# A change to a kernel

A Trainium2 kernel in raw Bass. Each change is traced through the code before it is run; then its result is given, and at the end why.

## The inputs

From the reference program:

~~~python
D_MODEL = 1024
BATCH = 1
SEQ = 256
DEPTH = 1
MIX_WIDTH = D_MODEL
HEAD_DIM = 64
ATTN_WIDTH = MIX_WIDTH // 2
GMLP_WIDTH = MIX_WIDTH - ATTN_WIDTH
N_ATTN_HEADS = ATTN_WIDTH // HEAD_DIM
N_GMLP_HEADS = GMLP_WIDTH // HEAD_DIM
GMLP_HEAD_DIM = GMLP_WIDTH // N_GMLP_HEADS
IN_PROJ_WIDTH = 3 * ATTN_WIDTH + 2 * GMLP_WIDTH
MOBA_BLOCK = 256
MOBA_TOPK = 3
Q_CHUNK = 32
GMLP_CHUNK = 128
D_FF = 2816
ROPE_THETA = 10000.0
NORM_EPS = 1e-6
N_MOD = 9
NEG_INF = -1e30
_first_inputs = first_inputs
_narrow_inputs = first_inputs
DEPTH_2 = 2
GRID_W = 64
CTX_LEN = 256
RMS_EPS = 1e-6
GN_EPS = 1e-6
NA_HEADS = 8
NA_HEAD_DIM = 64
NA_WIDTH = NA_HEADS * NA_HEAD_DIM
WIN_R = 8
WIN_C = 16
HY_WIDTH = D_MODEL - NA_WIDTH
HY_BANDS = 8
HY_EMB = 1 + 2 * HY_BANDS
HY_ORDER = 64
HY_TARGET = 1e-2
HY_FAST_PCT = 0.3
HY_SLOW_PCT = 1.5
EVEN_IN = 3 * NA_WIDTH + 3 * HY_WIDTH
EVEN_CAT = NA_WIDTH + HY_WIDTH
RET_HEADS = 4
RET_KEY_DIM = D_MODEL // RET_HEADS
RET_VAL_DIM = 2 * RET_KEY_DIM
def setup_inputs(seed=0):
    out = dict(first_inputs(seed))
    for name, value in second_inputs(seed + 1).items():
        if name != "x":
            out[name + "_2"] = value
    return out
def setup_inputs(seed=0):
    import zlib
    import numpy as np
    out = dict(_drawn_inputs(seed))
    spreads = {}
    factors = {'gmlp_ln_g': 3.032,
     'gmlp_ln_b': 2.913,
     'ctx_2': 24.954,
     'c_ctx_2': 15.047,
     'b_mod_2': 8.0,
     'norm_gain_2': 8.0,
     'na_q_gain_2': 64.0,
     'na_k_gain_2': 64.0,
     'na_rpb_2': 64.0,
     'hy_conv_b_2': 8.0,
     'hy_fw1_2': 8.0,
     'hy_fb1_2': 8.0,
     'hy_fw2_2': 7.957,
     'hy_fb2_2': 8.0,
     'hy_fw3_2': 7.97,
     'hy_fb3_2': 8.0,
     'hy_fw4_2': 7.992,
     'hy_freq_2': 8.0,
     'ret_logit_f_2': 43.832,
     'ret_logit_b_2': 43.352,
     'ret_in_2': 6.721,
     'ret_out_2': 6.771}
    for name, (base, spread) in spreads.items():
        noise = np.random.default_rng([zlib.crc32(name.encode()), seed]).standard_normal(out[name].shape)
        drawn = base * np.exp(spread * noise) if base else spread * noise
        out[name] = jnp.asarray(drawn.astype(out[name].dtype))
    for name, factor in factors.items():
        out[name] = (out[name] * factor).astype(out[name].dtype)
    return out
~~~

## The kernel

This version passes the check below. Parts that the changes do not touch are left out, as marked.

~~~python
from contextlib import ExitStack
import numpy as np
import concourse.bass as bass
from concourse import mybir
P = 128
D = 1024
SEQ = 256
N_FF = 2816
KD = D // P
KF = N_FF // P
EPS = 1e-6
F32 = mybir.dt.float32
# ... lines 13 to 16 left out
BLK = 2048
DBLK = 11 * P
CREDIT = 2
HEADS = 8
NEG = -1e30
ROUND = 12582912.0
VEC = {}
# ... lines 24 to 28 left out
    VEC[_n] = _at
# ... lines 30 to 42 left out
BASE, INFO = {}, {}
# ... lines 44 to 46 left out
    INFO[_n] = (_m, _b, _t)
    _at += _b
# ... lines 49 to 56 stand in the diff
ADA_BASE = {}
_at = ADA_FIRST
# ... lines 59 to 62 left out
NORMS = {}
# ... lines 64 to 66 left out
    NORMS[_n] = (_r, _c, _k)
# ... lines 68 to 99 left out
def y_before(name):
    r, base, _ = NORMS[name]
# ... lines 102 to 104 left out
SUMMED_NORMS = list(SUMMED.values())
# ... lines 106 to 116 left out
def two_blocks(nc, x_t, ctx_t, vec, w_t, w_d, w_ada, emb_t, fw1, fw23, fw4, window, dft, rope1, sgu_w, sgu_b,
               causal, na_bias, rope2, dist, consts, out_t):
    at = [nc.sbuf_usable_end - nc.sbuf_bytes_remaining]
    at[0] = (at[0] + 63) // 64 * 64
    end = nc.sbuf_usable_end
    def sb(name, shape, dt=F32):
        size = int(np.prod(shape[1:])) * 4
        t = nc.alloc_sbuf_tensor_at(name, shape, dt, offset=at[0])
        at[0] += (size + 31) // 32 * 32
        assert at[0] <= end, (name, at[0], end)
        return t
    X = sb("X", [P, KD, 512])
    small = sb("small", [P, 64])
    cact = sb("cact", [P, 32])
    at[0] += 128
    y_at = at[0]
    Yh = sb("Yh", [P, 4096], F32R)
    YhB = nc.alloc_sbuf_tensor_at("YhB", [P, 4096], F32R, offset=y_at - 64)
    V = sb("V", [P, NVEC])
    MOD = sb("MOD", [P, 216, 2])
    at[0] += 192
    yl_at = at[0]
    Yl = sb("Yl", [P, 4096], F32R)
    YlB = nc.alloc_sbuf_tensor_at("YlB", [P, 4096], F32R, offset=yl_at - 64)
    raw = sb("raw", [P, 2, BLK])
    whi = sb("whi", [P, 2, BLK], F32R)
    wlo = sb("wlo", [P, 2, BLK], F32R)
    ada = sb("ada", [P, 2, KD * P])
    ones = sb("ones", [P, P])
    ident = sb("ident", [P, P])
    TMP = sb("TMP", [P, 2, 512])
    SUM = TMP[:, 0, :]
    SQ = sb("SQ", [P, 2, 512])
    RS = sb("RS", [P, 512])
    at[0] = (at[0] + 64 - 128 + 255) // 256 * 256 + 128
    region = at[0]
# ... lines 153 to 162 left out
    FA = sb("FA", [64, 256]); FK = sb("FK", [64, 256]); FS = sb("FS", [64, 3, 256])
    WIN = sb("WIN", [P, 2, 512]); HN = sb("HN", [P, 2, 1024]); CS = sb("CS", [P, 1024])
    HF = nc.alloc_sbuf_tensor_at("HF", [P, 8, 512], F32, offset=y_at - 64)[:, :, 256:512]
    DF0 = nc.alloc_sbuf_tensor_at("DF0", [P, 8, 512], F32, offset=yl_at - 64)[:, 2:6, 256:512]
# ... lines 167 to 180 stand in the diff
    SW = sb("SW", [P, 8, P]); SBI = sb("SBI", [P, 4, P]); MG = sb("MG", [P, 8, 256]); VG = sb("VG", [P, 2, 512])
    ROT = sb("ROT", [P, 2, 256])
    S1 = sb("S1", [P, 2, 384]); P1 = sb("P1", [P, 2, 384]); PT1 = sb("PT1", [P, 2, 384])
    keys_of = (slice(0, 128), slice(128, 384))
# ... lines 185 to 193 left out
    at[0] = region - 64
# ... lines 195 to 208 left out
    def out_lo(kt):
        at = 512 * (kt // 4) + 256
# ... lines 211 to 217 left out
    Yh8, Yl8, YhB8, YlB8 = rhs_t(Yh), rhs_t(Yl), rhs_t(YhB), rhs_t(YlB)
    def row_view(name):
        return (YhB8, YlB8) if name in SHORT_ROWS else (Yh8, Yl8)
    def inner_of(name):
        return (HhB, HlB) if INFO[name][2] == 256 else (Hh, Hl)
    def vcol(name, i=0, rows=P):
        return V[0:rows, VEC[name] + i:VEC[name] + i + 1]
    def mod(which, n, chunk, stream):
        return MOD[:, 72 * which + 8 * n + chunk, stream:stream + 1]
# ... lines 227 to 232 left out
    sem = Sems()
    with ExitStack() as ctx:
        pg = [ps("pg0", [P, 2, 512]), ps("pg1", [P, 2, 512])]
        px = [ps(f"px{i}", [P, 2, 512]) for i in range(2)]
# ... lines 237 to 249 left out
        def norm_bank(name):
            return px[0] if name == "b1_0" else pg[0]
        def spectrum_bank(g):
            return (pg[0][:, 1, :], px[0][:, 0, :], px[0][:, 1, :], pg[1][:, 1, :])[g]
        def root_bank(name):
            return px[0][:, 1, :] if name == "b1_0" else pg[1][:, 0, :]
# ... lines 256 to 266 left out
        def _(sp):
            def unit(step, n):
                sp.wait_ge(sem["ada_used"], step + (n - 2 + CREDIT + 1))
                sp.dma_start(ada[:, n % 2, :], w_ada[bass.ds(step + n, 1), :, :].rearrange("a p n -> (a p) n"))\
# ... lines 271 to 278 stand in the diff
                for b, (kind, x) in enumerate(B1_IN):
                    n = base + b
                    sp.wait_ge(sem["lo_ready"], n - 2 + CREDIT + 1)
                    sp.dma_start(raw[:, n % 2, :], w_t[first + B1_AT[kind] + x, :, :]).then_inc(sem[f"raw{n % 2}_in"], 16)
# ... lines 283 to 295 left out
                    sp.wait_ge(sem["lo_ready"], n - 2 + CREDIT + 1)
                    sp.dma_start(raw[:, n % 2, :], w_t[first + L0_AT[kind] + x, :, :]).then_inc(sem[f"raw{n % 2}_in"], 16)
                    if b == 1:
                        sp.wait_ge(sem["pe_block"], CREDIT + base)
                        sp.dma_start(BD[:], consts[:, 2, :]).then_inc(sem["mix_in"], 16)
                    if b == 3:
                        sp.wait_ge(sem["ada_used"], ADA_BASE["l0_in"] + CREDIT)
# ... lines 303 to 310 left out
                    sp.wait_ge(sem["lo_ready"], n - 2 + CREDIT + 1)
                    sp.dma_start(raw[:, n % 2, :], w_t[first + b, :, :]).then_inc(sem[f"raw{n % 2}_in"], 16)
                    if b == 1:
                        sp.wait_ge(sem["pe_block"], CREDIT + base)
# ... lines 315 to 317 left out
                        sp.wait_ge(sem["ada_used"], 216 + CREDIT)
                        sp.dma_start(DIST, dist).then_inc(sem["dist_in"], 16)
            def load(name):
# ... lines 321 to 329 left out
                mode, blocks, _ = INFO[name]
# ... lines 331 to 335 left out
                def weights(j, u):
                    sp.wait_ge(sem["lo_ready"], j * 2 + (base + u - 2 + CREDIT + 1))
                    sp.dma_start(raw[:, u % 2, 0:size], src[bass.ds(j * 2 + (first + u), 1), :, :].rearrange("a p n -> (a p) n"))\
                        .then_inc(sem[f"raw{u % 2}_in"], 16)
                def units(j, u):
                    for k in range(rate):
                        unit(j * 2 * rate, ADA_BASE[name] + u * rate + k)
                if not rate:
# ... lines 344 to 349 stand in the diff
                    with sp.Fori(0, blocks // 2 - 1) as j:
                        weights(j, 1)
                        units(j, 0)
                        weights(j, 2)
# ... lines 354 to 368 left out
        def _(pool):
            pool.memset(ones[:], 1.0).then_inc(sem["ones_ready"], 1)
            pool.sem_inc(sem["square_used"], CREDIT)
# ... lines 372 to 375 left out
                pool.wait_ge(sem["square_ready"], base + 1)
# ... lines 377 to 379 left out
                    pool.wait_ge(sem["square_ready"], base + c + 1)
                    pool.wait_ge(sem["square_used"], base + c + CREDIT)
                    pool.tensor_tensor(SUM[:, 0:tokens], SUM[:, 0:tokens], SQ[:, c % 2, 0:tokens], ALU.add)\
                        .then_inc(sem["square_used"], 1)
# ... lines 384 to 387 left out
                pool.wait_ge(sem["hi_ready"], n + 1)
                pool.wait_ge(sem["lo_ready"], n + CREDIT)
# ... lines 390 to 392 left out
                ins.then_inc(sem["lo_ready"], 1)
# ... lines 394 to 412 left out
            def ctx_squares(k):
                c = (k + 1) // 2
                if k == 0:
                    pool.wait_ge(sem["ctx_in"], 16)
                    ins = pool.tensor_tensor(ctx_sum, X[:, 0, 256:512], X[:, 0, 256:512], ALU.mult)
                else:
                    pool.wait_ge(sem["ctx_pool"], k)
                    if k % 2:
                        ins = pool.tensor_tensor(ctx_square, X[:, c, 256:512], X[:, c, 256:512], ALU.mult)
                    else:
                        ins = pool.tensor_tensor(ctx_sum, ctx_sum, ctx_square, ALU.add)
                ins.then_inc(sem["ctx_pool"], 1)
# ... lines 425 to 435 stand in the diff
                                   HN[:, :, 512:1024].rearrange("p a (b n) -> p a b n", n=256), op).then_inc(sem["pool_unit"], 1)
            hidden_lo("b1_gu1")
# ... lines 438 to 449 stand in the diff
            pool.affine_select(out=SW[:, :, :], in_=SW[:, :, :], pattern=[[0, HEADS], [1, P]], compare_op=ALU.is_ge, fill=0.0,
                               base=0, channel_multiplier=-1).then_inc(sem["sgu_w_ready"], 1)
            for n in range(BASE["b1_in"] + 3, BASE["b1_in"] + 12):
                block_lo(n)
# ... lines 454 to 468 left out
            pool.wait_ge(sem["pe_block"], CREDIT + base)
            bias_load(0)
            bias_load(1)
            pool.wait_ge(sem["lo_ready"], base + 2 + CREDIT)
# ... lines 473 to 502 left out
        def _(act):
# ... lines 504 to 518 left out
            def hi_static(n, size):
                act.wait_ge(sem[f"raw{n % 2}_in"], (n // 2 + 1) * 16)
                act.wait_ge(sem["pe_block"], n - 2 + CREDIT + 1)
                act.activation(whi[:, n % 2, 0:size], raw[:, n % 2, 0:size], ACT.Copy).then_inc(sem["hi_ready"], 1)
            def hi_loop(n, step, size):
                act.wait_ge(sem[f"raw{n % 2}_in"], step * 8 + (n // 2 + 1) * 16)
                act.wait_ge(sem["pe_block"], step + (n - 2 + CREDIT + 1))
                act.activation(whi[:, n % 2, 0:size], raw[:, n % 2, 0:size], ACT.Copy).then_inc(sem["hi_ready"], 1)
            def nothing(j, u):
                pass
            def gate_evac(name):
                tokens = INFO[name][2]
                ev = EVAC[name][1]
                def evac(j, u):
                    act.wait_ge(sem["pe_block"], j * 2 + (BASE[name] + u + CREDIT + 1))
                    act.wait_ge(sem["dve_evac"], j * 2 + (ev + u - 1))
                    act.activation(SQ[:, u, 0:tokens], pg[u][:, 0, 0:tokens], ACT.Silu).then_inc(sem["gate_ready"], 1)
                    act.wait_ge(sem["dve_evac"], j * 2 + (ev + u + 1))
                    act.activation(inner_of(name)[0][:, bass.ds(j * 2 + u, 1), 0:tokens], TMP[:, u:u + 1, 0:tokens], ACT.Copy)\
                        .then_inc(sem["h_hi"], 1)
# ... lines 539 to 545 stand in the diff
                if name == "b1_1":
                    keep_spectrum(0)
                    keep_spectrum(1)
                act.wait_ge(sem["square_used"], base + k + CREDIT)
# ... lines 550 to 560 stand in the diff
                    act.wait_ge(sem["scaled"], base + c + 1)
                    for s, cols in streams(tokens):
                        ins = act.activation(row_view(name)[0][:, c + post, cols], TMP[:, c % 2, cols], ACT.Identity, bias=shift(c, s)) \
                            if shift else act.activation(row_view(name)[0][:, c + post, cols], TMP[:, c % 2, cols], ACT.Copy)
                    ins.then_inc(sem["y_hi"], 1)
# ... lines 566 to 572 left out
                act.wait_ge(sem["square_used"], base + 6 + CREDIT)
# ... lines 574 to 581 left out
                        act.activation(SQ[:, 1, 256:512], X[:, 7, 256:512], ACT.Square).then_inc(sem["square_ready"], 1)
                    if c == 5:
                        act.wait_ge(sem["square_used"], base + k + CREDIT)
                        act.activation(small[:, 18:20], px[1][:, 1, 0:2], ACT.Sqrt, bias=small[:, 0:1], scale=1.0 / D)\
                            .then_inc(sem["rms_ready"], 1)
# ... lines 587 to 589 left out
                            act.wait_ge(sem["pe_block"], n - 2 + CREDIT + 1)
                        part = slice(512 * (c - 4), 512 * (c - 3))
                        ins = act.activation(whi[:, n % 2, part], raw[:, n % 2, part], ACT.Copy)
                ins.then_inc(sem["hi_ready"], 1)
            def rest_hi(name, shift, chunks):
                for c in chunks:
                    act.wait_ge(sem["scaled"], NORMS[name][1] + c + 1)
                    act.activation(row_view(name)[0][:, c, 256:512], TMP[:, c % 2, 256:512], ACT.Identity, bias=shift(c, 1)).then_inc(sem["y_hi"], 1)
            def squares(name):
                mode, _, tokens = INFO[name]
                _, base, _ = NORMS[SUMMED[name]]
                done = EVAC[name][1]
                def evac(j, u):
# ... lines 603 to 611 left out
                        act.wait_ge(sem["square_used"], m + (base + CREDIT))
                        act.activation(SQ[:, :, 0:tokens], X[:, bass.ds(m, 2), 0:tokens], ACT.Square).then_inc(sem["square_ready"], 2)
# ... lines 614 to 617 left out
                    act.wait_ge(sem["square_used"], m + (base - 1 + CREDIT))
                    ins = act.activation(SQ[:, v:v + 1, 0:tokens], X[:, bass.ds(m, 1), 0:tokens], ACT.Square)
                    if name == "b1_down2":
# ... lines 621 to 661 stand in the diff
                    .then_inc(sem["filter_done"], 1)
            def ctx_hi(evac):
# ... lines 664 to 678 left out
            def merged_norm():
                r, base, _ = NORMS["final"]
                second("l0_gu1")
                act.wait_ge(sem["square_used"], base + 8 + CREDIT)
                act.activation(small[:, 16:18], pg[1][:, 0, 0:2], ACT.Sqrt, bias=small[:, 0:1], scale=1.0 / D).then_inc(sem["rms_ready"], 1)
                act.wait_ge(sem["rms_inverse"], wide.index("final") + 1)
                act.activation(small[:, 18:20], small[:, 22:24], ACT.Sqrt, bias=small[:, 0:1], scale=1.0 / D).then_inc(sem["rms_ready"], 1)
                for c in range(8):
                    act.wait_ge(sem["scaled"], base + c + 1)
                    act.activation(Yh8[:, c, 0:256], TMP[:, c % 2, 0:256], ACT.Identity, bias=mod(1, 0, c, 0)).then_inc(sem["y_hi"], 1)
            def ffn(blockname, i, tokens):
                which = ("b1", "l0", "l1").index(blockname)
                if blockname + str(i) == "l00":
                    merged_norm()
# ... lines 693 to 702 stand in the diff
                ahead(name, 4, ctx_hi(after) if name == "b1_down2" else after, True)
            ffn("b1", 0, 256)
            norm("b1_1", lambda c: X[:, c, 0:256], 256, lambda c, s: mod(0, 3, c, s), 0, "b1_in")
# ... lines 706 to 709 left out
                act.activation(whi[:, n % 2, :], raw[:, n % 2, :], ACT.Copy).then_inc(sem["hi_ready"], 1)
# ... lines 711 to 721 left out
            def att_exp(h):
# ... lines 723 to 725 left out
                for qt in range(2):
                    at = 4 + 2 * (h % 2) + qt
# ... lines 728 to 741 left out
                    act.activation(SQ4[:, h // 2, :], MG[:, h // 2, :], ACT.Square).then_inc(sem["square_ready"], 1)
# ... lines 743 to 779 left out
                act.activation(TMP4[:, c, :], MG[:, 4 + c, :], ACT.Square).then_inc(sem["square_ready"], 1)
            act.preload_act_table(ACT.Sqrt)
            r, base, _ = NORMS["merge"]
            act.wait_ge(sem["square_used"], base + 8 + CREDIT)
            act.activation(small[:, 16:20], pg[1][:, 1, 0:4], ACT.Sqrt, bias=small[:, 0:1], scale=1.0 / 512)\
                .then_inc(sem["rms_ready"], 1)
            b1_next_hi(9)
            for c in range(8):
                act.wait_ge(sem["scaled"], base + c + 1)
# ... lines 789 to 798 left out
                act.activation(whi[:, n % 2, :], raw[:, n % 2, :], ACT.Copy).then_inc(sem["hi_ready"], 1)
# ... lines 800 to 909 left out
                act.wait_ge(sem["pe_block"], n + CREDIT + 1)
# ... lines 911 to 941 left out
        def _(pe):
            pe.sem_inc(sem["pe_block"], CREDIT)
            def three(out, w_hi, w_lo, y_hi, y_lo, first, last):
                pe.matmul(out, w_hi, y_hi, start=first, stop=False)
                pe.matmul(out, w_hi, y_lo, start=False, stop=False)
                return pe.matmul(out, w_lo, y_hi, start=False, stop=last)
            def spread(columns):
                for bank, col in columns:
                    for kt in range(8):
                        m = pe.matmul(px[bank][:, kt // 4, P * (kt % 4):P * (kt % 4) + P],
                                      cact[:, 4 * kt + col:4 * kt + col + 1].broadcast_to([P, P]), ident[:, :],
                                      start=True, stop=True)
                m.then_inc(sem["c_spread"], 1)
# ... lines 955 to 962 left out
                pe.wait_ge(sem["lo_ready"], n + CREDIT + 1)
# ... lines 964 to 966 left out
                last.then_inc(sem["pe_block"], 1)
                pe.wait_ge(sem["lo_ready"], n + CREDIT + 2)
# ... lines 969 to 978 left out
                last.then_inc(sem["pe_block"], 1)
            def lead_total(name):
                r, base, k = NORMS[name]
                pe.wait_ge(sem["square_used"], base + k - 1 + CREDIT)
                units_done = {"l0_1": ADA_BASE["l0_in"], "l1_0": 216}
                if name in units_done:
                    pe.wait_ge(sem["ada_used"], units_done[name] + CREDIT)
# ... lines 986 to 999 left out
                pe.wait_ge(sem["square_ready"], base + k)
                for t in range(2):
                    m = pe.matmul(px[1][:, 1, t:t + 1], SQ[:, 1, 256 + P * t:256 + P * t + P], ones[:, 0:1], start=False, stop=(t == 1))
                m.then_inc(sem["square_used"], 1)
            def rest_turn(name):
                pe.wait_ge(sem["rms_inverse"], wide.index(name) + 1)
                for t in range(2):
                    m = pe.matmul(px[0][:, 1, P * t:P * t + P], small[:, 22 + t:23 + t].broadcast_to([P, P]), ident[:, :], start=True, stop=True)
                m.then_inc(sem["rms_spread"], 1)
# ... lines 1009 to 1021 left out
                    last.then_inc(sem["pe_block"], 1)
# ... lines 1023 to 1027 left out
                pe.wait_ge(sem["lo_ready"], n + CREDIT + 1)
                part = lead_products(name, 0, n, False)
                pe.wait_ge(sem["dve_evac"], ebase)
                pe.wait_ge(sem["lo_ready"], n + CREDIT + 2)
# ... lines 1032 to 1038 left out
                    pe.wait_ge(sem["y_lo"], base + kt + 1)
                    for half in range(2):
                        last = part(kt, half, second)
                last.then_inc(sem["pe_block"], 1)
# ... lines 1043 to 1045 left out
                last.then_inc(sem["pe_block"], 1)
# ... lines 1047 to 1058 left out
                                pe.wait_ge(sem["lo_ready"], j * 4 + (base + 2 * v + half + CREDIT + 1))
# ... lines 1060 to 1124 left out
            def turn_back(name, tokens):
                pe.wait_ge(sem["rms_inverse"], wide.index(name) + 1)
                for t in range(tokens // P):
                    m = pe.matmul(root_bank(name)[:, P * t:P * t + P], small[:, 20 + t:21 + t].broadcast_to([P, P]), ident[:, :],
                                  start=True, stop=True)
                m.then_inc(sem["rms_spread"], 1)
# ... lines 1131 to 1141 left out
            def merged_start():
# ... lines 1143 to 1148 left out
                def total(squares, first):
# ... lines 1150 to 1162 left out
                for col in (22, 20):
                    for t in range(2):
                        at = P * t + (0 if col == 22 else 256)
# ... lines 1166 to 1182 left out
            def ffn(blockname, i, tokens):
# ... lines 1184 to 1188 left out
                if blockname + str(i) == "l10":
                    lead_blocks("l1_0", "l1_gu1")
# ... lines 1191 to 1230 stand in the diff
                for b in range(2):
                    for jt in range(2):
# ... lines 1233 to 1700 left out
        def _(dve):
            count = [0]
            def link(ins):
# ... lines 1704 to 1711 stand in the diff
            def lo_static(n, size):
                dve.wait_ge(sem["hi_ready"], n + 1)
                dve.tensor_tensor(wlo[:, n % 2, 0:size], raw[:, n % 2, 0:size], whi[:, n % 2, 0:size].bitcast(F32), ALU.subtract)\
                    .then_inc(sem["lo_ready"], 1)
            def lo_loop(n, step, size):
                dve.wait_ge(sem["hi_ready"], step + (n + 1))
                dve.tensor_tensor(wlo[:, n % 2, 0:size], raw[:, n % 2, 0:size], whi[:, n % 2, 0:size].bitcast(F32), ALU.subtract)\
                    .then_inc(sem["lo_ready"], 1)
# ... lines 1720 to 1731 stand in the diff
                dve.wait_ge(sem[f"ada{n % 2}_in"], step * 8 + 16 * ((n - ADA_FIRST) // 2 + 1))
                slot = 56 + 4 * (n % 2)
                total, part = small[:, slot:slot + streams], small[:, slot + 2:slot + 3]
# ... lines 1735 to 1749 left out
            def units(name, step, u):
                rate = ADA_RATE.get(name, 0)
                for k in range(rate):
                    unit(step * rate, ADA_BASE[name] + u * rate + k, 1 if ADA_BASE[name] < 72 else 2)
# ... lines 1754 to 1757 left out
            def gain(which, n):
# ... lines 1759 to 1761 left out
                scale = MOD[:, 72 * which + 24 * n + 8:72 * which + 24 * n + 16, 0:ns]
# ... lines 1763 to 1805 left out
            def resid_evac(name, which, n):
                mode, _, tokens = INFO[name]
# ... lines 1808 to 1814 left out
                def evac(j, u):
# ... lines 1816 to 1823 left out
                    else:
                        dve.wait_ge(sem["pe_block"], j * 2 + (base + u + CREDIT + 1))
                        add(j * 4 + 2 * u, u, 0)
                        add(j * 4 + 2 * u + 1, u, 1).then_inc(sem["dve_evac"], 1)
# ... lines 1828 to 1836 stand in the diff
                if yb:
                    dve.wait_ge(sem["y_lo"], yb)
                def lo(c):
                    dve.wait_ge(sem["y_hi"], yb + c + 1)
                    for s, cols in streams(tokens):
                        hi_part = row_view(name)[0][:, c + post, cols].bitcast(F32)
                        if shift:
                            ins = dve.scalar_tensor_tensor(row_view(name)[1][:, c + post, cols], TMP[:, c % 2, cols], shift(c, s), hi_part,
# ... lines 1845 to 1848 left out
                for c in range(k):
                    if c >= 2:
                        dve.wait_ge(sem["y_lo"], yb + c - 1)
                    for s, cols in streams(tokens):
                        ins = dve.scalar_tensor_tensor(TMP[:, c % 2, cols], chunks_of(c)[:, cols], gain(c, s), inverse[:, cols], ALU.mult, ALU.mult)
                    ins.then_inc(sem["scaled"], 1)
# ... lines 1855 to 1862 stand in the diff
                r, base, k = NORMS[name]
                down = LEAD[name]
# ... lines 1865 to 1937 left out
            def merged_norm():
                r, base, _ = NORMS["final"]
# ... lines 1940 to 1963 left out
                for c in range(8):
                    ins = dve.scalar_tensor_tensor(X[:, c, 0:256], X[:, c, 0:256], vcol("norm_final", c), RS[:, 0:256], ALU.mult, ALU.mult)
                link(ins)
                dve.wait_ge(sem["lo_ready"], BASE["l0_gu1"] + 2 + CREDIT)
            def ffn(blockname, i, which, tokens, k):
                if blockname + str(i) == "l00":
                    merged_norm()
                elif blockname + str(i) == "l10":
# ... lines 1972 to 1982 stand in the diff
                half_gate(which, 2 * i)
                name = f"{blockname}_down{i + 1}"
                after = resid_evac(name, which, 6 * i + 2)
                ahead(name, 4, ctx_y(after) if name == "b1_down2" else after, True)
            dve.wait_ge(sem["vec_in"], 16)
            two_pi = 2.0 * np.pi
# ... lines 1989 to 2024 stand in the diff
            def b1_keep_v(i):
                x, tt = B1_IN[i // 2][1], i % 2
# ... lines 2027 to 2039 left out
            def att_maximum(h):
                at = 4 + 2 * (h % 2)
# ... lines 2042 to 2048 left out
            def att_scale(h):
                at = 12 + 2 * (h % 2)
# ... lines 2051 to 2505 left out
~~~

## The check

Each version is built for the chip and then run in the instruction-level simulator with its race detector on. The run must end, and the outputs must be finite and agree with the reference within bounds. A version can fail by a data race, a semaphore race, a deadlock, NaN or inf, wrong values, a read of memory that it has not written, or a refusal by the build. The simulator fills memory that was never written with NaN and refuses most reads of bytes that still belong to an earlier tile.

## Change 1, to the kernel above

~~~diff
--- before.py
+++ after.py
@@ -49,8 +49,8 @@
 NBLOCKS = _at
 ORDER = [p[0] for p in PHASES]
 ADA_FIRST = 16
-POOL_UNITS = (9, 11, 12, 13)
-DVE_UNITS = (0, 1, 2, 3, 4, 5, 6, 7, 8, 10, 14, 15)
+POOL_UNITS = (1, 10, 3, 13, 5, 7)
+DVE_UNITS = (8, 0, 9, 2, 11, 12, 4, 14, 6, 15)
 ADA_RATE = {"b1_gu1": 1, "b1_down1": 1, "b1_gu2": 1, "l0_gu1": 2, "l0_down1": 1,
             "l0_gu2": 2, "l0_down2": 1}
 ADA_MORE = {"b1_in": 18, "l0_down1": 2}
@@ -167,14 +167,9 @@
     taps = nc.alloc_sbuf_tensor_at("HP", [P, 22, 512], F32, offset=region - 64)
     def HP(part):
         return taps[:, 14 + 4 * part:18 + 4 * part, 256:512]
-    at[0] = region + 43776
-    ADA0 = sb("ADA0", [P, 11, KD * P])
-    ADA1 = nc.alloc_sbuf_tensor_at("ADA1", [P, 4, KD * P], F32, offset=y_at)
-    ADA2 = nc.alloc_sbuf_tensor_at("ADA2", [P, KD * P], F32, offset=yl_at)
+    FIRST = sb("FIRST", [P, 15, KD * P])
     def first_unit(n):
-        if n < 11:
-            return ADA0[:, n, :]
-        return ADA1[:, n - 11, :] if n < 15 else ADA2[:, :]
+        return FIRST[:, n, :] if n < 15 else ada[:, 1, :]
     over()
     QK1 = sb("QK1", [P, 8, 256]); VN1 = sb("VN1", [P, 2, 512]); GU = sb("GU", [P, 8, 256])
     ROPE1 = sb("ROPE1", [P, 2, 256]); ROT1 = sb("ROT1", [P, P]); CAU = sb("CAU", [P, 384])
@@ -271,8 +266,14 @@
                     .then_inc(sem[f"ada{n % 2}_in"], 16)
             sp.dma_start(V[:, :], vec).then_inc(sem["vec_in"], 16)
             sp.dma_start(ident[:, :], consts[:, 0, :]).then_inc(sem["const_in"], 16)
-            for n in range(ADA_FIRST):
-                sp.dma_start(first_unit(n), w_ada[n, :, :]).then_inc(sem[f"ada_first{n // 2}"], 16)
+            sp.dma_start(X[:, 0:4, 0:256], x_t[:, 0:4, :]).then_inc(sem["x_in"], 16)
+            sp.dma_start(X[:, 4:8, 0:256], x_t[:, 4:8, :]).then_inc(sem["x_more_in"], 16)
+            for c in range(8):
+                for n in (8 + c, c):
+                    sp.dma_start(first_unit(n), w_ada[n, :, :]).then_inc(sem[f"ada_first{n % 8}"], 16)
+                if c in (3, 4):
+                    u = c - 3
+                    sp.dma_start(raw[:, u, :], w_t[u, :, :]).then_inc(sem[f"raw{u}_in"], 16)
             def load_b1_in():
                 base = BASE["b1_in"]
                 first = sum(INFO[p][1] for p in ORDER[:ORDER.index("b1_in")] if INFO[p][0] != "d")
@@ -344,6 +345,15 @@
                     with sp.Fori(0, blocks // 2) as j:
                         weights(j, 0)
                         weights(j, 1)
+                    return
+                if name == "b1_gu1":
+                    with sp.Fori(0, blocks // 2 - 1) as j:
+                        units(j, 0)
+                        weights(j, 2)
+                        units(j, 1)
+                        weights(j, 3)
+                    units(blocks // 2 - 1, 0)
+                    units(blocks // 2 - 1, 1)
                     return
                 weights(0, 0)
                 if blocks > 2:
@@ -425,11 +435,24 @@
             for k, n in enumerate(POOL_UNITS):
                 if k == 0:
                     pool.wait_ge(sem["c_kept"], 1)
-                pool.wait_ge(sem[f"ada_first{n // 2}"], 32)
+                pool.wait_ge(sem[f"ada_first{n % 8}"], 32)
                 pool.tensor_tensor(first_unit(n), first_unit(n), CS[:, :], ALU.mult).then_inc(sem["pool_unit"], 1)
             pool.dma_start(DF0, dft[:, 0:2].rearrange("p a b n -> p (a b) n")).then_inc(sem["dft_in"], 16)
-            pool.wait_ge(sem["taps_used"], 1)
-            pool.wait_ge(sem["lo_ready"], CREDIT + 2)
+            def block_lo(n):
+                pool.wait_ge(sem["hi_ready"], n + 1)
+                for q in range(4):
+                    part = slice(512 * q, 512 * q + 512)
+                    ins = pool.tensor_tensor(wlo[:, n % 2, part], raw[:, n % 2, part], whi[:, n % 2, part].bitcast(F32), ALU.subtract)
+                ins.then_inc(sem["lo_ready"], 1)
+            pool.wait_ge(sem["lo_ready"], CREDIT + 1)
+            block_lo(1)
+            pool.wait_ge(sem["taps_copied"], 2)
+            pool.wait_ge(sem["filter_more_in"], 32)
+            pool.wait_ge(sem["ada_used"], ADA_FIRST + CREDIT)
+            for tt in range(2):
+                taps_of = HN[:, tt, :].rearrange("p (a n) -> p a n", a=2)
+                pool.tensor_tensor(taps_of, taps_of, WIN[:, tt:tt + 1, :].broadcast_to([P, 2, 512]), ALU.mult).then_inc(sem["taps_weighted"], 1)
+            pool.wait_ge(sem["taps_weighted"], 2)
             for part, op in ((0, ALU.add), (1, ALU.subtract)):
                 pool.tensor_tensor(HP(part).rearrange("p (a b) n -> p a b n", b=2),
                                    HN[:, :, 0:512].rearrange("p a (b n) -> p a b n", n=256),
@@ -438,12 +461,6 @@
             sum_squares("b1_1")
             pool.wait_ge(sem["filter_done"], 4)
             pool.dma_start(spectrum_dram.rearrange("p a b (c n) -> p (a b c) n", n=256), HF).then_inc(sem["spectrum_out"], 16)
-            def block_lo(n):
-                pool.wait_ge(sem["hi_ready"], n + 1)
-                for q in range(4):
-                    part = slice(512 * q, 512 * q + 512)
-                    ins = pool.tensor_tensor(wlo[:, n % 2, part], raw[:, n % 2, part], whi[:, n % 2, part].bitcast(F32), ALU.subtract)
-                ins.then_inc(sem["lo_ready"], 1)
             pool.wait_ge(sem["lo_ready"], BASE["b1_in"] + 2 + CREDIT)
             block_lo(BASE["b1_in"] + 2)
             pool.wait_ge(sem["mix_in"], 96)
@@ -539,7 +556,7 @@
                 return evac
             def norm(name, chunks_of, tokens, shift, post, following=None):
                 r, base, k = NORMS[name]
-                if name not in SUMMED_NORMS and name != "b1_0":
+                if name not in SUMMED_NORMS:
                     for c in range(k):
                         act.wait_ge(sem["square_used"], base + c - 1 + CREDIT)
                         act.activation(SQ[:, c % 2, 0:tokens], chunks_of(c), ACT.Square).then_inc(sem["square_ready"], 1)
@@ -550,11 +567,6 @@
                 n = tokens // P
                 act.activation(small[:, 16:16 + n], norm_bank(name)[:, 0, 0:n], ACT.Sqrt, bias=small[:, 0:1], scale=1.0 / D)\
                     .then_inc(sem["rms_ready"], 1)
-                if name == "b1_0":
-                    unit_sum(2)
-                    hi_static(0, BLK)
-                    unit_sum(3)
-                    hi_static(1, BLK)
                 if following:
                     second(following)
                 for c in range(k):
@@ -621,41 +633,74 @@
                         ins = act.activation(SQ[:, v, 256:512], X[:, m, 0:256], ACT.Square, scale=vcol("norm_final", m))
                     ins.then_inc(sem["square_ready"], 1)
                 return evac
+            act.preload_act_table(ACT.Silu)
             for t, src in ((EMB, emb_t), (FW1, fw1), (FW23, fw23)):
                 act.dma_start(t[:], src).then_inc(sem["filter_in"], 16)
-            act.dma_start(FW4[:], fw4).then_inc(sem["fw4_in"], 16)
-            act.dma_start(X[:, 0:4, 0:256], x_t[:, 0:4, :]).then_inc(sem["x_in"], 16)
-            act.dma_start(X[:, 4:8, 0:256], x_t[:, 4:8, :]).then_inc(sem["x_more_in"], 16)
             act.wait_ge(sem["vec_in"], 16)
             act.activation(cact[:, :], V[:, VEC["c"]:VEC["c"] + 32], ACT.Silu).then_inc(sem["cact_ready"], 1)
-            act.dma_start(WIN[:], window).then_inc(sem["window_in"], 16)
-            act.wait_ge(sem["c_spread"], 1)
-            act.activation(CS[:, :].rearrange("p (a n) -> p a n", a=2), px[1][:, :, :], ACT.Copy).then_inc(sem["c_kept"], 1)
-            def unit_sum(k):
-                n, total = POOL_UNITS[k], small[:, 40 + k:41 + k]
+            act.dma_start(FW4[:], fw4).then_inc(sem["filter_more_in"], 16)
+            act.dma_start(WIN[:], window).then_inc(sem["filter_more_in"], 16)
+            def first_square(c):
+                act.wait_ge(sem["square_used"], c - 1 + CREDIT)
+                act.activation(SQ[:, c % 2, 0:256], X[:, c, 0:256], ACT.Square).then_inc(sem["square_ready"], 1)
+            def first_sine(layer):
+                act.wait_ge(sem["small_ready"], layer + 2)
+                act.activation(FS[:, layer, :], pg[0][0:64, 0, 0:256], ACT.Sin).then_inc(sem["sine_ready"], 1)
+            def unit_sum(n):
+                k = POOL_UNITS.index(n)
+                total = small[:, 40 + k:41 + k]
                 act.wait_ge(sem["pool_unit"], k + 1)
                 act.activation(first_unit(n), first_unit(n), ACT.Copy, accum_out=total).then_inc(sem["unit_done"], 1)
                 act.wait_ge(sem["unit_done"], 2 * k + 1)
-                act.activation(MOD[:, n, 0:1], total, ACT.Identity, bias=V[:, VEC["b_mod"] + n:VEC["b_mod"] + n + 1])\
-                    .then_inc(sem["unit_done"], 1)
-            def first_square(c):
-                act.wait_ge(sem["square_used"], c - 1 + CREDIT)
-                act.activation(SQ[:, c % 2, 0:256], X[:, c, 0:256], ACT.Square).then_inc(sem["square_ready"], 1)
-            for layer in range(3):
-                act.wait_ge(sem["sine_arg"], layer + 1)
-                act.activation(FS[:, layer, :], FA[:, :], ACT.Sin).then_inc(sem["sine_ready"], 1)
-                if layer == 1:
-                    act.wait_ge(sem["x_in"], 16)
-                    for c in range(4):
-                        first_square(c)
+                if n < 8:
+                    ins = act.activation(MOD[:, n, 0:1], total, ACT.Identity, bias=V[:, VEC["b_mod"] + n:VEC["b_mod"] + n + 1])
+                else:
+                    act.wait_ge(sem["small_ready"], 1)
+                    ins = act.activation(MOD[:, n, 0:1], total, ACT.Identity, bias=small[:, 20 + n:21 + n], scale=vcol("norm_ffn1", n - 8))
+                ins.then_inc(sem["unit_done"], 1)
+            def first_hi(c):
+                act.wait_ge(sem["scaled"], c + 1)
+                if c in POOL_UNITS:
+                    act.wait_ge(sem["unit_done"], 2 * POOL_UNITS.index(c) + 2)
+                else:
+                    act.wait_ge(sem["ada_used"], CREDIT + DVE_UNITS.index(c) + 1)
+                act.activation(YhB8[:, c, 0:256], TMP[:, c % 2, 0:256], ACT.Identity, bias=mod(0, 0, c, 0)).then_inc(sem["y_hi"], 1)
+            act.wait_ge(sem["x_in"], 16)
+            first_square(0)
+            first_square(1)
+            act.wait_ge(sem["c_spread"], 1)
+            act.activation(CS[:, :].rearrange("p (a n) -> p a n", a=2), px[1][:, :, :], ACT.Copy).then_inc(sem["c_kept"], 1)
+            first_square(2)
+            first_square(3)
+            first_sine(0)
             act.wait_ge(sem["x_more_in"], 16)
-            first_square(4)
-            first_square(5)
-            unit_sum(0)
+            for c in range(4, 8):
+                first_square(c)
+            act.preload_act_table(ACT.Sqrt)
+            act.wait_ge(sem["square_used"], 8 + CREDIT)
+            act.activation(small[:, 16:18], pg[0][:, 1, 0:2], ACT.Sqrt, bias=small[:, 0:1], scale=1.0 / D).then_inc(sem["rms_ready"], 1)
+            act.preload_act_table(ACT.Silu)
+            first_sine(1)
             unit_sum(1)
-            first_square(6)
-            first_square(7)
-            act.preload_act_table(ACT.Sqrt)
+            unit_sum(10)
+            first_hi(0)
+            first_sine(2)
+            first_hi(1)
+            hi_static(0, BLK)
+            first_hi(2)
+            act.wait_ge(sem["filter_sum"], 4)
+            for tt in range(2):
+                act.activation(HN[:, tt, :].rearrange("p (a n) -> p a n", a=2), pg[tt][:, :, :], ACT.Copy).then_inc(sem["taps_copied"], 1)
+            unit_sum(3)
+            hi_static(1, BLK)
+            first_hi(3)
+            unit_sum(13)
+            first_hi(4)
+            unit_sum(5)
+            first_hi(5)
+            first_hi(6)
+            unit_sum(7)
+            first_hi(7)
             def keep_spectrum(g):
                 act.wait_ge(sem["taps_spectrum"], g + 1)
                 act.activation(HF[:, 2 * g:2 * g + 2, :], spectrum_bank(g).rearrange("p (b n) -> p b n", n=256), ACT.Copy, scale=1.0 / 256)\
@@ -693,10 +738,11 @@
                 elif blockname + str(i) == "l10":
                     lead_norm("l1_0", lambda c, s: mod(2, 0, c, s), "l1_gu1")
                     rest_hi("l1_0", lambda c, s: mod(2, 0, c, s), range(8))
-                else:
+                elif blockname + str(i) != "b10":
                     norm(f"{blockname}_{2 * i}", lambda c: X[:, c, 0:tokens], tokens,
-                         lambda c, s: mod(which, 6 * i, c, s), 0, f"{blockname}_gu{i + 1}" if blockname + str(i) != "b10" else None)
-                act.preload_act_table(ACT.Silu)
+                         lambda c, s: mod(which, 6 * i, c, s), 0, f"{blockname}_gu{i + 1}")
+                if blockname + str(i) != "b10":
+                    act.preload_act_table(ACT.Silu)
                 ahead(f"{blockname}_gu{i + 1}", 2, gate_evac(f"{blockname}_gu{i + 1}"))
                 name = f"{blockname}_down{i + 1}"
                 after = squares(name) if name in SUMMED else nothing
@@ -1191,40 +1237,63 @@
                     product("l1_gu1", 2)
                     product("l1_down1")
                     return
+                if blockname + str(i) == "b10":
+                    product("b1_gu1", 2)
+                    product("b1_down1")
+                    return
                 norm(f"{blockname}_{2 * i}", tokens)
                 if f"{blockname}_gu{i + 1}" in ("b1_gu2", "l0_gu2"):
                     spread([(1, 2), (0, 3)])
                 product(f"{blockname}_gu{i + 1}")
                 product(f"{blockname}_down{i + 1}")
-            pe.wait_ge(sem["cact_ready"], 1)
-            pe.wait_ge(sem["ones_ready"], 1)
-            pe.wait_ge(sem["const_in"], 16)
-            spread([(1, 0)])
             def first_sums(a, b):
                 for c in range(a, b):
                     pe.wait_ge(sem["square_ready"], c + 1)
                     for t in range(2):
-                        m = pe.matmul(norm_bank("b1_0")[:, 0, t:t + 1], SQ[:, c % 2, P * t:P * t + P], ones[:, 0:1],
+                        m = pe.matmul(pg[0][:, 1, t:t + 1], SQ[:, c % 2, P * t:P * t + P], ones[:, 0:1],
                                       start=(c == 0 and t == 0), stop=(c == 7 and t == 1))
                     m.then_inc(sem["square_used"], 1)
-            pe.wait_ge(sem["filter_in"], 48)
-            for layer in range(3):
+            def filter_layer(layer):
                 if layer:
                     pe.wait_ge(sem["sine_ready"], layer)
                 pe.matmul(pg[0][0:64, 0, 0:256], FW1[:, :] if layer == 0 else FW23[:, layer - 1, :],
                           EMB[:, :] if layer == 0 else FS[:, layer - 1, :], start=True, stop=True).then_inc(sem["filter_sum"], 1)
+            def first_block(u, chunks):
+                for kt in chunks:
+                    pe.wait_ge(sem["y_lo"], kt + 1)
+                    for half in range(2):
+                        w = slice(256 * kt + P * half, 256 * kt + P * half + P)
+                        last = three(pg[u][:, half, 0:256], whi[:, u, w], wlo[:, u, w], YhB8[:, kt, 0:256], YlB8[:, kt, 0:256], kt == 0, kt == 7)
+                if kt == 7:
+                    last.then_inc(sem["pe_block"], 1)
+            pe.wait_ge(sem["cact_ready"], 1)
+            pe.wait_ge(sem["const_in"], 16)
+            spread([(1, 0)])
+            pe.wait_ge(sem["ones_ready"], 1)
+            pe.wait_ge(sem["filter_in"], 48)
+            filter_layer(0)
             first_sums(0, 4)
+            filter_layer(1)
+            first_sums(4, 8)
+            turn_back("b1_0", 256)
+            filter_layer(2)
+            pe.wait_ge(sem["rms_ready"], 1)
             pe.wait_ge(sem["sine_ready"], 3)
-            pe.wait_ge(sem["fw4_in"], 16)
+            pe.wait_ge(sem["filter_more_in"], 32)
             for tt in range(2):
                 for half in range(2):
                     m = pe.matmul(pg[tt][:, half, :], FS[:, 2, P * tt:P * tt + P], FW4[:, 512 * half:512 * half + 512],
                                   start=True, stop=True)
             m.then_inc(sem["filter_sum"], 1)
-            first_sums(4, 8)
-            turn_back("b1_0", 256)
-            pe.wait_ge(sem["taps_used"], 1)
-            product("b1_gu1")
+            pe.wait_ge(sem["taps_copied"], 2)
+            pe.wait_ge(sem["lo_ready"], CREDIT + 1)
+            first_block(0, range(0, 4))
+            pe.wait_ge(sem["lo_ready"], CREDIT + 2)
+            first_block(1, range(0, 4))
+            for kt in (4, 5, 6, 7):
+                first_block(0, (kt,))
+                first_block(1, (kt,))
+            product("b1_gu1", 2)
             product("b1_down1")
             def taps_spectrum(g):
                 part, f = g // 2, g % 2
@@ -1704,8 +1773,7 @@
                 count[0] += 1
                 ins.then_inc(sem["dve_chain"], 1)
                 dve.wait_ge(sem["dve_chain"], count[0])
-            dve.memset(small[:, :], EPS).then_inc(sem["eps_ready"], 1)
-            dve.wait_ge(sem["eps_ready"], 1)
+            link(dve.memset(small[:, :], EPS))
             dve.sem_inc(sem["dve_evac"], CREDIT)
             dve.sem_inc(sem["lo_ready"], CREDIT)
             dve.sem_inc(sem["ada_used"], CREDIT)
@@ -1720,12 +1788,15 @@
             def first_units(*numbers):
                 for n in numbers:
                     k = DVE_UNITS.index(n)
-                    dve.wait_ge(sem[f"ada_first{n // 2}"], 32)
+                    dve.wait_ge(sem[f"ada_first{n % 8}"], 32)
                     w, total = first_unit(n).rearrange("p (a n) -> p a n", a=2), small[:, 56 + k % 2:57 + k % 2]
                     dve.tensor_tensor_reduce(w, w, px[1][:, :, :], 1.0, 0.0, ALU.mult, ALU.add, total).then_inc(sem["ada_sum"], 1)
                     dve.wait_ge(sem["ada_sum"], k + 1)
-                    dve.tensor_scalar(MOD[:, n, 0:1], total, V[:, VEC["b_mod"] + n:VEC["b_mod"] + n + 1], None, ALU.add)\
-                        .then_inc(sem["ada_used"], 1)
+                    if n < 8:
+                        ins = dve.tensor_scalar(MOD[:, n, 0:1], total, V[:, VEC["b_mod"] + n:VEC["b_mod"] + n + 1], None, ALU.add)
+                    else:
+                        ins = dve.tensor_scalar(MOD[:, n, 0:1], total, vcol("norm_ffn1", n - 8), small[:, 20 + n:21 + n], ALU.mult, ALU.add)
+                    ins.then_inc(sem["ada_used"], 1)
                     if k >= 1:
                         dve.wait_ge(sem["ada_used"], k + CREDIT)
             def unit(step, n, streams):
@@ -1828,9 +1899,8 @@
                 return evac
             def norm(name, chunks_of, tokens, gain, shift, post, following=None):
                 r, base, k = NORMS[name]
-                if name != "b1_0":
-                    dve.wait_ge(sem["rms_ready"], r + 1)
-                    dve.reciprocal(small[:, 20:20 + tokens // P], small[:, 16:16 + tokens // P]).then_inc(sem["rms_inverse"], 1)
+                dve.wait_ge(sem["rms_ready"], r + 1)
+                dve.reciprocal(small[:, 20:20 + tokens // P], small[:, 16:16 + tokens // P]).then_inc(sem["rms_inverse"], 1)
                 dve.wait_ge(sem["rms_spread"], wide.index(name) + 1)
                 inverse = root_bank(name)
                 yb = y_before(name)
@@ -1855,8 +1925,6 @@
                     if c:
                         lo(c - 1)
                 lo(k - 1)
-                if name == "b1_0":
-                    lo_static(1, BLK)
                 if following:
                     lo_static(BASE[following] + 1, BLK)
             def lead_norm(name, gate, gain, shift, following):
@@ -1972,11 +2040,10 @@
                     gain(2, 0)
                     lead_norm("l1_0", lambda s: mod(1, 8, 7, s), lambda c, s: mod(2, 1, c, s), lambda c, s: mod(2, 0, c, s), "l1_gu1")
                     rest("l1_0", lambda c, s: mod(2, 1, c, s), lambda c, s: mod(2, 0, c, s))
-                else:
+                elif blockname + str(i) != "b10":
                     gain(which, 2 * i)
                     norm(f"{blockname}_{2 * i}", lambda c: X[:, c, 0:tokens], tokens, lambda c, s: mod(which, 6 * i + 1, c, s),
-                         lambda c, s: mod(which, 6 * i, c, s), 0,
-                         f"{blockname}_gu{i + 1}" if blockname + str(i) != "b10" else None)
+                         lambda c, s: mod(which, 6 * i, c, s), 0, f"{blockname}_gu{i + 1}")
                 if f"{blockname}_gu{i + 1}" in ("b1_gu2", "l0_gu2"):
                     dve.wait_ge(sem["c_spread"], 2 if blockname == "b1" else 3)
                 ahead(f"{blockname}_gu{i + 1}", 2, hidden_evac(f"{blockname}_gu{i + 1}", k * KF))
@@ -1989,36 +2056,69 @@
             c1 = 6.28125
             c2 = float(np.round((two_pi - c1) * 2 ** 22) / 2 ** 22)
             c3 = two_pi - c1 - c2
-            for layer in range(3):
+            link(dve.tensor_scalar(small[:, 28:36], V[:, VEC["b_mod"] + 8:VEC["b_mod"] + 16], 1.0, None, ALU.add))
+            dve.tensor_tensor(small[:, 28:36], small[:, 28:36], V[:, VEC["norm_ffn1"]:VEC["norm_ffn1"] + 8], ALU.mult)\
+                .then_inc(sem["small_ready"], 1)
+            def sine_argument(layer):
+                arg = pg[0][0:64, 0, 0:256]
                 dve.wait_ge(sem["filter_sum"], layer + 1)
                 if layer:
                     dve.wait_ge(sem["sine_ready"], layer)
-                link(dve.tensor_scalar(FA[:, :], pg[0][0:64, 0, 0:256], vcol("ffn_vec", layer, 64), vcol("ffn_vec", 3, 64),
-                                       ALU.add, ALU.mult))
-                link(dve.tensor_scalar(FK[:, :], FA[:, :], 1.0 / two_pi, ROUND, ALU.mult, ALU.add))
+                link(dve.tensor_scalar(arg, arg, vcol("ffn_vec", layer, 64), vcol("ffn_vec", 3, 64), ALU.add, ALU.mult))
+                link(dve.tensor_scalar(FK[:, :], arg, 1.0 / two_pi, ROUND, ALU.mult, ALU.add))
                 link(dve.tensor_scalar(FK[:, :], FK[:, :], ROUND, None, ALU.subtract))
                 for part in (c1, c2, c3):
-                    link(dve.scalar_tensor_tensor(FA[:, :], FK[:, :], -part, FA[:, :], ALU.mult, ALU.add))
-                dve.tensor_scalar(FA[:, :], FA[:, :], 3.1415925, -3.1415925, ALU.min, ALU.max).then_inc(sem["sine_arg"], 1)
-                if layer == 0:
-                    dve.wait_ge(sem["c_kept"], 1)
-                first_units(2 * layer, 2 * layer + 1)
-            first_units(6, 7, 8)
-            dve.wait_ge(sem["window_in"], 16)
-            dve.wait_ge(sem["filter_sum"], 4)
-            for tt in range(2):
-                ins = dve.tensor_tensor(HN[:, tt, :].rearrange("p (a n) -> p a n", a=2), pg[tt][:, :, :],
-                                        WIN[:, tt:tt + 1, :].broadcast_to([P, 2, 512]), ALU.mult)
-            ins.then_inc(sem["taps_used"], 1)
-            first_units(10)
-            r, base, _ = NORMS["b1_0"]
-            dve.wait_ge(sem["rms_ready"], r + 1)
+                    link(dve.scalar_tensor_tensor(arg, FK[:, :], -part, arg, ALU.mult, ALU.add))
+                dve.tensor_scalar(arg, arg, 3.1415925, -3.1415925, ALU.min, ALU.max).then_inc(sem["small_ready"], 1)
+            def first_scale(c):
+                if 8 + c in POOL_UNITS:
+                    dve.wait_ge(sem["unit_done"], 2 * POOL_UNITS.index(8 + c) + 2)
+                else:
+                    dve.wait_ge(sem["ada_used"], CREDIT + DVE_UNITS.index(8 + c) + 1)
+                if c >= 2:
+                    dve.wait_ge(sem["y_lo"], c - 1)
+                dve.scalar_tensor_tensor(TMP[:, c % 2, 0:256], X[:, c, 0:256], mod(0, 1, c, 0), root_bank("b1_0")[:, 0:256], ALU.mult, ALU.mult)\
+                    .then_inc(sem["scaled"], 1)
+            def first_lo(c):
+                dve.wait_ge(sem["y_hi"], c + 1)
+                dve.scalar_tensor_tensor(YlB8[:, c, 0:256], TMP[:, c % 2, 0:256], mod(0, 0, c, 0), YhB8[:, c, 0:256].bitcast(F32),
+                                         ALU.add, ALU.subtract).then_inc(sem["y_lo"], 1)
+            sine_argument(0)
+            dve.wait_ge(sem["small_ready"], 1)
+            dve.wait_ge(sem["c_kept"], 1)
+            first_units(8, 0)
+            sine_argument(1)
+            first_units(9)
+            dve.wait_ge(sem["rms_ready"], 1)
             dve.reciprocal(small[:, 20:22], small[:, 16:18]).then_inc(sem["rms_inverse"], 1)
-            first_units(14, 15)
+            sine_argument(2)
+            dve.wait_ge(sem["rms_spread"], 1)
+            first_scale(0)
+            first_scale(1)
+            first_units(2)
+            first_lo(0)
+            first_lo(1)
+            first_scale(2)
+            first_units(11)
+            first_lo(2)
             lo_static(0, BLK)
+            first_scale(3)
+            first_units(12)
+            first_lo(3)
+            first_scale(4)
+            first_units(4)
+            first_scale(5)
+            first_lo(4)
+            first_units(14)
+            first_scale(6)
+            first_lo(5)
+            first_units(6, 15)
+            first_lo(6)
+            first_scale(7)
+            first_lo(7)
             dve.wait_ge(sem["unit_done"], 2 * len(POOL_UNITS))
-            dve.sem_inc(sem["ada_sum"], len(POOL_UNITS))
-            dve.sem_inc(sem["ada_used"], len(POOL_UNITS))
+            dve.sem_inc(sem["ada_sum"], ADA_FIRST - len(DVE_UNITS))
+            dve.sem_inc(sem["ada_used"], ADA_FIRST - len(DVE_UNITS))
             ffn("b1", 0, 0, 256, 0)
             gain(0, 1)
             norm("b1_1", lambda c: X[:, c, 0:256], 256, lambda c, s: mod(0, 4, c, s), lambda c, s: mod(0, 3, c, s), 0, "b1_in")
~~~

### Trace

1. Hunks in order.
- Unit lists: six POOL units, ten DVE units.
- `FIRST` [P,15,1024] replaces ADA0/1/2; unit 15 goes to `ada[:, 1, :]`.
- SP: X loads, unit pairs (8+c, c) on `ada_first{n % 8}`, two early `raw` loads.
- SP `load`: special loop for `b1_gu1`.
- POOL: unit waits, `block_lo(1)`, window multiply on `HN`, `taps_weighted`.
- ACT: `norm` loses the b1_0 cases; new prologue with `first_sine` reading `pg[0][0:64, 0, 0:256]`, Sqrt of `pg[0][:, 1, 0:2]`, `first_hi`, copies of `pg[tt]` into `HN`.
- PE: `first_sums` moves to `pg[0][:, 1]`; `first_block`; `product("b1_gu1", 2)`.
- DVE: `small[:, 28:36]`, `sine_argument` in place in PSUM, `first_scale`, `first_lo`, new order.

2. `ada_first`. Units n and n+8 share `ada_first{n % 8}`, two DMAs of 16 each. Every consumer waits for 32, so both have landed.

3. `small_ready`. DVE increments once for `small[:, 28:36]`, then once per `sine_argument`. `first_sine(layer)` waits layer+2: 2, 3, 4. All increments come from DVE. Units with n ≥ 8 read `small[:, 20+n]`, columns 28..35; DVE has `wait_ge(small_ready, 1)` before `first_units(8, 0)`, and ACT waits inside `unit_sum`. The reciprocal writes columns 20:22, which are disjoint.

4. Argument bank `pg[0][:, 0]`. Is PE's overwrite ordered after ACT's read? `filter_layer(layer)` waits `sine_ready >= layer`. DVE waits `filter_sum >= layer+1`, and ACT waits `small_ready`. The FW4 matmuls wait `sine_ready >= 3`. `first_sums` writes bank 1 of `pg[0]`, a different 2 KiB bank, so no collision arises with DVE or ACT in bank 0. The Sqrt read of bank 1 waits `square_used >= 8 + CREDIT`, and FW4 overwrites it only after `rms_ready >= 1`. DVE writes fp32 to PSUM, and `scalar_tensor_tensor(arg, FK, -part, arg)` has one PSUM tensor input; both are legal per the Trainium skill, "PSUM — Partial Sum Buffer".

5. Sqrt bias `small[:, 0:1]` comes from DVE's memset. ACT has passed `small_ready >= 2` in `first_sine(0)`, which follows the linked memset, so the bytes are written.

6. Opening trips for deadlock. PE: spread, layer 0, sums 0..3, then `filter_layer(1)` needs `sine_ready` 1. ACT: squares 0, 1, the CS copy, then squares 2 and 3 wait `square_used` 3 and 4, supplied by sums 0 and 1. `first_sine(0)` follows DVE's `sine_argument(0)`. Squares 4 and 5 need 5 and 6, already supplied; 6 and 7 need sums 4 and 5, which come after layer 1 issues. `turn_back` needs `rms_inverse` 1. DVE gives it after `sine_argument(1)`, unit 9 and `rms_ready` 1. `sine_argument(2)` needs `filter_sum` 3, which needs `sine_ready` 2 from ACT after the Sqrt. No cycle here.

7. Middle trips. `first_scale(1)` needs `ada_used` 2+2+1=5, reached after units 8, 0, 9. `first_scale(2)` (unit 10, POOL index 1) needs `unit_done` 4; ACT gives it before `first_hi(0)`. `first_hi(2)` needs `ada_used` 6 (unit 2) and `scaled` 3. ACT's copies need `filter_sum` 4, which has no later dependency. `first_hi(3)` needs `scaled` 4, after `lo_static(0)`, whose `hi_ready` 1 was already given. `first_scale(5)` (unit 13) needs `unit_done` 8; `unit_sum(13)` precedes `first_hi(4)` and needs POOL, and its `small_ready` 1 was already given. `first_hi(6)` needs `ada_used` 2+8+1=11, reached in `first_units(6, 15)` before `first_lo(6)`. `first_scale(7)` needs 12. Final count: 2+10+6=18=`ADA_FIRST + CREDIT`, which releases POOL's window multiply.

8. `TMP` reuse. `first_scale(c)` waits `y_lo >= c-1`, so `first_lo(c-2)` has finished, and that instruction had waited `y_hi >= c-1` for ACT's read.

9. `px[1]` readers. DVE reads it in `first_units` only after `c_kept`, so ACT's copy has ended and the banks are not shared in time. `px[0][:, 1]` is written by `turn_back` and read after `rms_spread` 1.

10. `lo_ready`. DVE raises it to 3 with `lo_static(0)`; POOL waits for 3 before `block_lo(1)` raises it to 4, so value 3 has one source. For block 2, the printed `lo_loop` waits only `hi_ready >= 3`. `hi_loop` waits `pe_block >= n+1 = 3`, which means block 0 is complete, and also waits on `raw0_in` 32. PE passes `lo_ready >= 4` before it finishes block 0 (kt 4..7 follow that wait). DVE's increment to 5 therefore follows POOL's increment.

11. `ada[:, 1]` as unit 15. SP's `unit(17)` waits `ada_used >= 18`, which comes after DVE's `sem_inc`. `first_units` ends with a wait only for `k + CREDIT` = 11, so the `sem_inc` of 6 may run before the twelfth increment completes. Unit 16 waits 17: 11+6=17 can meet it, or 12+6=18. The removed code had the same shape, but safety has to come from the lines. After unit 15, `first_scale(7)` waits `ada_used >= 12`, so the value is 12 before `sem_inc` and jumps to 18. The DVE accumulator slot `small[:, 56 + k%2]` is guarded by the `k + CREDIT` wait.

12. SP counts for `b1_gu1`. In the loop, `weights(j, 2)` waits `lo_ready >= 2j+3` and reads source block 2j+2. At j=0, `units(0, 0)` comes first and needs 17, so block 2 waits until DVE's prologue ends; DVE's prologue needs only blocks 0 and 1. The tail `units(blocks//2-1, ·)` passes an integer step; `load_b1_in` and the other tails are left out.

13. `HN` against `FIRST`. `sb` places `FIRST` after `CS`, 61440 bytes, disjoint from FA..CS. Does it overlap the hidden buffer written during `b1_gu1`? Hidden evacuation begins after the DVE prologue and `unit_done` 12, when every unit has been consumed. `taps` spans region−64 + 45056 bytes, and `HP` writes follow `ada_used >= 18`. `HN` and `WIN` are now read later than before, after the DVE prologue ends and while ACT's `gate_evac` may write `HhB`. The HP step already read `HN` in that period, after `lo_ready >= CREDIT + 2`. `WIN` is new in that period. The filter buffers' start address lies in lines 153 to 162, which are left out, so the overlap cannot be formed. The old base `region + 43776` suggests the filter buffers lay below ADA0, inside the hidden area. The same applies to the space total: FIRST grows by 16384 bytes over ADA0, from an unprinted base.

14. The `DF0` DMA goes into `Yl` columns 256:512; `first_lo` writes 0:256 of the same shifted view. `first_hi` and the HF writes are likewise column-disjoint.

15. POOL in-place `taps_of` multiply: it waits `taps_copied` 2 and `filter_more_in` 32, and HP waits `taps_weighted` 2. PE overwrites `pg[0]`/`pg[1]` only after `taps_copied >= 2`. In `first_block`, halves are separate banks, each with `start` at kt 0.

16. Weighing. No printed line gives a certain fault. The riskiest printed access is PE reusing `pg[tt]` after ACT's copy, closed by `pe.wait_ge(sem["taps_copied"], 2)`. The residual risk is the late POOL work on `WIN` and `HN` against hidden-buffer writes, with addresses unprinted, which would be a data race. The forecast is a pass.

Verdict before the run: it passes the check (chance of passing: 57 in 100).

### Result

The version passed the check. It also gave the right result on a Trainium2 chip.

## Why change 1 passed

A near version failed with a data race:

~~~text
PsumBankConflict: PSUM bank conflict (core 0): DVE READ(px1) and the earlier Activation READ(px1) both use PSUM bank 6, partitions 0-31, and nothing orders them: the earlier instruction is Activation instruction #9 and engine DVE is only synchronized with Activation instructions through #4.
Prior Instruction I-1653 : ACT Activation wait:S[c_spread]>=1 out=[dt.float32@CS_80_set:[[1024, 128], [1, 1024]]] in=[dt.float32@px1_set:[[1024, 128], [1, 1024]], 0, 1, 0] func=ActivationFunctionType.Copy  update:S[c_kept]++1
[cut]
~~~

From that version to this one:

~~~diff
--- before.py
+++ after.py
@@ -2086,5 +2086,5 @@
             sine_argument(0)
             dve.wait_ge(sem["small_ready"], 1)
-            dve.wait_ge(sem["c_spread"], 1)
+            dve.wait_ge(sem["c_kept"], 1)
             first_units(8, 0)
             sine_argument(1)
~~~

The exposed place is `px[1]`, the bank pair that `spread([(1, 0)])` fills. It has two readers on different engines. ACT copies `px[1][:, :, :]` into `CS` and increments `c_kept`. DVE reads `px[1][:, :, :]` in the `tensor_tensor_reduce` of `first_units`.

The deciding rule stands in the Trainium skill, "PSUM — Partial Sum Buffer": two engines on one bank × quadrant at once collide, read against read included, and the readers can get wrong data. The message applies the same rule.

The line that keeps it right is `dve.wait_ge(sem["c_kept"], 1)` ahead of `first_units(8, 0)`. ACT's copy has completed before DVE's first read.

The near version waits on `c_spread` there. That orders DVE after PE's write only. ACT's copy waits on the same `c_spread>=1`, so that wait does not order the two readers against each other. The message names that copy, I-1653, with `update:S[c_kept]++1`, and says DVE is synchronized with Activation only through #4 while the copy is #9. No earlier DVE wait covers it: `sine_argument(0)` skips the `sine_ready` wait at layer 0. The DVE instruction is cut from the message; it is likely the reduce of unit 8. The near version on a chip: not run.

The trace in hindsight. Step 9 decided it: DVE reads `px[1]` "only after `c_kept`", so ACT's copy has ended.

Step 6's count "squares 2 and 3 wait `square_used` 3 and 4, supplied by sums 0 and 1" holds from an initial `CREDIT` of 2, since 2+1=3 and 2+2=4. Step 11 first says that the `sem_inc` of 6 may run before the twelfth increment completes, and then rightly rules this out by the wait in `first_scale(7)`. Recounted, the conclusions of steps 6, 7, 10 and 11 all stand.

Steps 12 and 13 rested on left-out lines, and step 13 guessed the filter buffers' place from `region + 43776`. The pass settles, for the checker, the space total and the late POOL access to `WIN` and `HN`; the chip run gave the right result.

To carry over. When a prologue is reordered and both ACT and DVE read one PSUM bank, check that the second reader's waits cover the first reader's completion. A shared wait on the matmul's semaphore orders each reader after PE but not after each other.
